# A change to a kernel

A Trainium2 kernel in Tile. Each change is traced through the code before it is run; then its result is given, and at the end why.

## The inputs

From the reference program:

~~~python
D_MODEL = 1024
BATCH = 1
SEQ = 256
DEPTH = 2
GRID_W = 64
CTX_LEN = 256
N_MIXERS = 2
N_ATT_LAYERS = (DEPTH + 1) // 2
N_SSM_LAYERS = DEPTH // 2
ATT_HEADS = 16
ATT_KV_HEADS = 4
HEAD_DIM = 64
ATT_GROUP = ATT_HEADS // ATT_KV_HEADS
ATT_DIM = ATT_HEADS * HEAD_DIM
ATT_IN_DIM = ATT_DIM + 2 * ATT_KV_HEADS * HEAD_DIM
WINDOW = 128
BLOCK = 128
SPAN = BLOCK + 2 * WINDOW
ROPE_BASE = 10000.0
ROPE_AXIS_DIM = HEAD_DIM // 2
SSM_D_INNER = 2 * D_MODEL
SSM_HEAD_DIM = 64
SSM_HEADS = SSM_D_INNER // SSM_HEAD_DIM
SSM_GROUPS = 4
SSM_GROUP_HEADS = SSM_HEADS // SSM_GROUPS
SSM_STATE = 128
SSM_CONV_W = 5
SSM_CHUNK = 128
SSM_CONV_DIM = SSM_D_INNER + 2 * SSM_GROUPS * SSM_STATE
SSM_IN_DIM = SSM_D_INNER + SSM_CONV_DIM + 2 * SSM_HEADS
SSM_NORM_GROUPS = SSM_GROUPS
FF_DIM = 4 * D_MODEL
N_MOD = 6
ALPHA = (2.0 * DEPTH) ** 0.25
BETA = (8.0 * DEPTH) ** -0.25
LN_EPS = 1e-5
RMS_EPS = 1e-5
NEG_INF = -1e30
kernel_name = 'hybrid_swa_ssd_flow_backbone'
def setup_inputs(seed: int = 0) -> dict:
    key = jax.random.key(seed)
    ks = jax.random.split(key, 24)
    f = jnp.float32
    d = D_MODEL
    def nrm(k, shape, scale):
        return jax.random.normal(k, shape, f) * scale
    dt0 = jnp.exp(jax.random.uniform(ks[15], (N_SSM_LAYERS, 2, SSM_HEADS), f, math.log(1e-3), math.log(1e-1)))
    return {
        'x': nrm(ks[0], (BATCH, SEQ, d), 1.0),
        'c': nrm(ks[1], (BATCH, d), 1.0),
        'ctx': nrm(ks[2], (BATCH, CTX_LEN, d), 1.0),
        'c_ctx': nrm(ks[3], (d,), 1.0),
        'w_mod': nrm(ks[4], (DEPTH, d, N_MOD * d), 0.5 * d ** -0.5),
        'b_mod': nrm(ks[5], (DEPTH, N_MOD * d), 0.02),
        'ln_mix_g': 1.0 + nrm(ks[6], (DEPTH, d), 0.02),
        'ln_mix_b': nrm(ks[7], (DEPTH, d), 0.02),
        'ln_ff_g': 1.0 + nrm(ks[8], (DEPTH, d), 0.02),
        'ln_ff_b': nrm(ks[9], (DEPTH, d), 0.02),
        'att_w_in': nrm(ks[10], (N_ATT_LAYERS, d, ATT_IN_DIM), d ** -0.5),
        'att_w_out': nrm(ks[11], (N_ATT_LAYERS, ATT_DIM, d), BETA * ATT_DIM ** -0.5),
        'att_sink': nrm(ks[12], (N_ATT_LAYERS, ATT_HEADS), 0.5),
        'ssm_w_in': nrm(ks[13], (N_SSM_LAYERS, d, SSM_IN_DIM), d ** -0.5),
        'ssm_conv_w': nrm(ks[14], (N_SSM_LAYERS, SSM_CONV_W, SSM_CONV_DIM), SSM_CONV_W ** -0.5),
        'ssm_conv_b': nrm(ks[16], (N_SSM_LAYERS, SSM_CONV_DIM), 0.02),
        'ssm_dt_bias': dt0 + jnp.log(-jnp.expm1(-dt0)),
        'ssm_a_log': jnp.log(jax.random.uniform(ks[17], (N_SSM_LAYERS, 2, SSM_HEADS), f, 1.0, 16.0)),
        'ssm_d': 1.0 + nrm(ks[18], (N_SSM_LAYERS, SSM_HEADS), 0.1),
        'ssm_norm_g': 1.0 + nrm(ks[19], (N_SSM_LAYERS, SSM_D_INNER), 0.02),
        'ssm_w_out': nrm(ks[20], (N_SSM_LAYERS, SSM_D_INNER, d), BETA * SSM_D_INNER ** -0.5),
        'ff_w1': nrm(ks[21], (DEPTH, d, FF_DIM), d ** -0.5),
        'ff_w2': nrm(ks[22], (DEPTH, FF_DIM, d), BETA * FF_DIM ** -0.5),
    }
def setup_inputs(seed=0):
    import zlib
    import numpy as np
    out = dict(_drawn_inputs(seed))
    spreads = {}
    factors = {'ctx': 5.478,
     'b_mod': 3.136,
     'att_sink': 64.0,
     'ssm_conv_b': 8.0,
     'ssm_d': 8.0,
     'ssm_norm_g': 36.208}
    for name, (base, spread) in spreads.items():
        noise = np.random.default_rng([zlib.crc32(name.encode()), seed]).standard_normal(out[name].shape)
        drawn = base * np.exp(spread * noise) if base else spread * noise
        out[name] = __import__('jax').numpy.asarray(drawn.astype(out[name].dtype))
    for name, factor in factors.items():
        out[name] = (out[name] * factor).astype(out[name].dtype)
    return out
~~~

## The kernel

This version passes the check below. Parts that the changes do not touch are left out, as marked.

~~~python
from contextlib import ExitStack
import numpy as np
import concourse.bass as bass
import concourse.tile as tile
from concourse import mybir
F32 = mybir.dt.float32
F32R = mybir.dt.float32r
BF16 = mybir.dt.bfloat16
AF = mybir.ActivationFunctionType
ALU = mybir.AluOpType
AX = mybir.AxisListType
PSUM = bass.MemoryType.PSUM
DRAM = bass.MemoryType.DRAM
ALPHA = 4.0 ** 0.25
EPS = 1e-5
LAG = 3
VEC = {}
_o = 0
for _n, _w in (("bmod", 96), ("mixg", 16), ("mixb", 16), ("ffg", 16), ("ffb", 16), ("convw", 120),
               ("convb", 24), ("normg", 16), ("dskip", 16), ("dtb", 1), ("alog", 1), ("sink", 16), ("c", 16)):
    VEC[_n] = (_o, _o + _w)
    _o += _w
NVEC = _o
CON = {}
# ... lines 25 to 28 left out
NCON = _o
NU = 102
NZ = 6
class Net:
    def __init__(self, tc, aps):
        self.tc, self.nc, self.a = tc, tc.nc, aps
        self.raw, self.wready, self.wpos, self.wout = None, {}, 0, 0
    def emit_w(self, n, halves=None):
        nc = self.nc
        half = n % 2
        if half == 0:
            self.raw = self.wraw.tile([128, 2048], F32, tag="raw", name=f"raw{n}")
# ... lines 41 to 43 left out
        if halves is None:
            wh = self.wsp.tile([128, 1024], F32R, tag="wh", name=f"wh{n}")
            wl = self.wsp.tile([128, 1024], F32R, tag="wl", name=f"wl{n}")
            self.wready[n] = (wh, wl)
            halves = [(wh[:, 0:512], wl[:, 0:512]), (wh[:, 512:1024], wl[:, 512:1024])]
        for q, (h, l) in enumerate(halves):
            c = slice(512 * q, 512 * q + 512)
            nc.scalar.copy(h, src[:, c])
            nc.vector.tensor_sub(l, src[:, c], h.bitcast(F32))
    def next_w(self, ahead=2):
        n = self.wout
        self.wout += 1
        while self.wpos < min(2 * NU, n + 1 + ahead):
            self.emit_w(self.wpos)
            self.wpos += 1
        wh, wl = self.wready.pop(n)
        return wh.rearrange("p (k c) -> p k c", c=128), wl.rearrange("p (k c) -> p k c", c=128)
    def gemm(self, ps, w, ah, al, c0, c1, ks=range(8)):
        mm = self.nc.tensor.matmul
        wh, wl = w
        for k in ks:
            mm(ps, wh[:, k, :], ah[k][:, c0:c1], start=(k == 0), stop=False)
            mm(ps, wh[:, k, :], al[k][:, c0:c1], start=False, stop=False)
            mm(ps, wl[:, k, :], ah[k][:, c0:c1], start=False, stop=(k == 7))
    def bank(self, tag, name, shape=(128, 512)):
        return self.ps.tile(list(shape), F32, tag=tag, name=name, bufs=dict(mm=4, aux=3, md=1)[tag])
    def vec(self, n):
        return self.vecs[:, VEC[n][0]:VEC[n][1]]
    def mods_mm(self, ps, k, wm):
        n = wm.shape[1] // 4
        for j in range(4):
            self.nc.tensor.matmul(ps[32 * j:32 * j + 32, 0:n], self.cs[:, k, :], wm[:, j * n:(j + 1) * n],
                                  start=(k == 0), stop=(k == 7))
    def mods_out(self, i, ps, n, cuts):
        nc = self.nc
        m4 = self.tmp.tile([128, 256], F32, tag="t1", name="m4")[:, :n]
        nc.scalar.copy(m4, ps[:, 0:n])
        q = n // 128
        pt = ps[:, 256:512]
        for c in range(q):
            nc.tensor.transpose(pt[:, c * 128:(c + 1) * 128], m4[:, c * 128:(c + 1) * 128], self.ident)
        ptv = pt[:, :n].rearrange("p (c j r) -> p j c r", c=q, j=4)
        for j0, w, t in cuts:
            bm = self.vec("bmod")[:, i * 48 + t:i * 48 + t + w]
            for v in range(2):
                nc.vector.tensor_tensor(self.mT[i][:, v, t:t + w].rearrange("p (j c) -> p j c", c=q),
                                        ptv[:, j0:j0 + w // q, :, v], bm.rearrange("p (j c) -> p j c", c=q),
                                        op=ALU.add)
            if 8 <= t < 16 or t == 32:
                nc.vector.tensor_scalar(self.mT[i][:, :, t:t + w], self.mT[i][:, :, t:t + w], 1.0, None, op0=ALU.add)
    def mods_load(self, i, b, k):
        wm = self.wm.tile([128, 1024], F32, tag="wm", name=f"wm{i}{b}{k}")
        self.nc.sync.dma_start(wm, self.a["w_mod"][i, b, :, k, :])
        return wm
    def mods(self, i, b, loaded=()):
        ps = self.bank("md", f"mod{i}{b}")
        for k in range(8):
            wm = loaded[k] if k < len(loaded) else self.mods_load(i, b, k)
            self.mods_mm(ps, k, wm)
            yield
        self.mods_out(i, ps, 256, [(0, 8, 8 * b)])
        yield
    def run(self, gen):
        for _ in gen:
            pass
    def affine(self, name, gv, bv, streams, scale, shift):
        nc = self.nc
        t = self.cst.tile([128, 6, 8], F32, name=name)
        for s in streams:
            nc.gpsimd.tensor_mul(t[:, 2 * s, :], gv, scale[:, s, :])
            nc.gpsimd.tensor_mul(t[:, 2 * s + 1, :], bv, scale[:, s, :])
            nc.gpsimd.tensor_add(t[:, 2 * s + 1, :], t[:, 2 * s + 1, :], shift[:, s, :])
        nc.gpsimd.tensor_scalar(t[:, 4, :], gv, ALPHA, 0.0, op0=ALU.mult, op1=ALU.add)
        nc.gpsimd.tensor_scalar(t[:, 5, :], bv, ALPHA, 0.0, op0=ALU.mult, op1=ALU.add)
        return t
    def split_u(self, s, k, src, sc, sh, uh, ul):
        nc = self.nc
        c = slice(256 * s, 256 * s + 256)
        nc.scalar.activation(uh[k][:, c], src, AF.Identity, bias=sh, scale=sc)
        t = self.tmp.tile([128, 256], F32, tag="t1", name="ut")
        nc.vector.tensor_scalar(t, src, sc, sh, op0=ALU.mult, op1=ALU.add)
        nc.vector.tensor_sub(ul[k][:, c], t, uh[k][:, c].bitcast(F32))
    def new_act(self, nm, n=8):
        return ([self.act.tile([128, 512], F32R, tag="ah", name=f"{nm}h{k}") for k in range(n)],
                [self.act.tile([128, 512], F32R, tag="al", name=f"{nm}l{k}") for k in range(n)])
    def pilot(self, s, bank):
        nc = self.nc
        p = bank[:, 256:512]
        for m in range(4):
            nc.tensor.matmul(p[32 * m:32 * m + 32, :], self.ones, self.X[s][:, m, :], start=True, stop=True)
        sm = self.tmp.tile([128, 256], F32, tag="t1", name="pil")
        nc.scalar.activation(sm, p, AF.Copy, scale=2.0)
        nc.tensor.matmul(p, self.avg, sm, start=True, stop=True)
        for h in range(4):
            x = self.X[s][:, 2 * h:2 * h + 2, :]
            nc.vector.tensor_tensor(x, x, p.unsqueeze(1).broadcast_to([128, 2, 256]), op=ALU.subtract)
    def stats(self, s, bank, m, n):
        nc = self.nc
        x = self.X[s][:, m:m + n, :]
        sq = self.t2.tile([128, 2, 256], F32, tag="t2", name=f"sq{m}")[:, :n, :]
        nc.scalar.activation(sq, x, AF.Square)
        for v, src in ((0, x), (64, sq)):
            for i in range(n):
                j = v + 32 * ((m + i) % 2)
                nc.tensor.matmul(bank[j:j + 32, 0:256], self.ones, src[:, i, :], start=(m + i < 2), stop=(m + i >= 6))
    def colsum(self, ps, src, ms):
        for m in ms:
            j = 32 * (m % 4)
            self.nc.tensor.matmul(ps[j:j + 32, :256], self.ones, src[:, m - ms[0], :], start=(m < 4), stop=(m >= 4))
    def spread(self, ps, nm):
        nc = self.nc
        sm = self.tmp.tile([128, 256], F32, tag="t1", name=f"{nm}s")
        nc.scalar.copy(sm, ps[:, :256])
        b = self.bank("aux", f"{nm}b")
        nc.tensor.matmul(b[:, :256], self.avg, sm, start=True, stop=True)
        return b[:, :256]
    def rstd(self, ps, nm, scale, eps):
        nc = self.nc
        sm = self.tmp.tile([128, 256], F32, tag="t1", name=f"{nm}s")
# ... lines 163 to 166 left out
        r = self.tmp.tile([128, 2], F32, tag="r2", name=f"{nm}r")
        nc.scalar.activation(r, t[:, 0:2], AF.Sqrt, bias=eps, scale=scale)
        nc.vector.reciprocal(r, r)
        d = self.tmp.tile([128, 256], F32, tag="t1", name=f"{nm}d")
# ... lines 171 to 176 left out
    def ln_ahead(self, s, nm, bank, X):
        nc = self.nc
        sm = self.tmp.tile([128, 256], F32, tag="t1", name=f"{nm}s")
# ... lines 180 to 185 left out
        r = self.tmp.tile([128, 2], F32, tag="r2", name=f"{nm}r")
# ... lines 187 to 190 left out
        d = self.tmp.tile([128, 256], F32, tag="t1", name=f"{nm}d")
# ... lines 192 to 202 left out
    def ln_joint(self, s, nm, mps, X):
        nc = self.nc
        mu = self.spread(mps, nm + "m")
        vps = self.bank("aux", f"{nm}v")
        for q in range(4):
            xs = X[:, 2 * q:2 * q + 2, :]
            nc.vector.tensor_tensor(xs, xs, mu.unsqueeze(1).broadcast_to([128, 2, 256]), op=ALU.subtract)
            sq = self.t2.tile([128, 2, 256], F32, tag="t2", name=f"{nm}q")
            nc.scalar.activation(sq, xs, AF.Square)
            self.colsum(vps, sq, range(2 * q, 2 * q + 2))
        return self.rstd(vps, nm + "w", 1.0, self.eps)
    def ln(self, s, nm, bank, aff, uh, ul, X, out=None, ahead=False):
        nc = self.nc
        rs = (self.ln_ahead if ahead else self.ln_joint)(s, nm, bank, X)
        for q in range(4):
            xs = X[:, 2 * q:2 * q + 2, :]
            nc.vector.tensor_tensor(xs, xs, rs.unsqueeze(1).broadcast_to([128, 2, 256]), op=ALU.mult)
            for k in (2 * q, 2 * q + 1):
                if out is not None:
                    g, b = (v[:, k:k + 1] for v in aff)
                    if k in (3, 7):
                        nc.vector.tensor_scalar(X[:, k, :], X[:, k, :], g, b, op0=ALU.mult, op1=ALU.add)
                    elif k in (1, 5):
                        nc.gpsimd.tensor_scalar(X[:, k, :], X[:, k, :], g, b, op0=ALU.mult, op1=ALU.add)
                    else:
                        nc.scalar.activation(X[:, k, :], X[:, k, :], AF.Identity, scale=g, bias=b)
                    continue
                self.split_u(s, k, X[:, k, :], aff[:, 2 * s, k:k + 1], aff[:, 2 * s + 1, k:k + 1], uh, ul)
                nc.gpsimd.tensor_scalar(X[:, k, :], X[:, k, :], aff[:, 4, k:k + 1], aff[:, 5, k:k + 1],
                                        op0=ALU.mult, op1=ALU.add)
            if out is not None:
                nc.sync.dma_start(out[:, 2 * q:2 * q + 2, :], xs)
    def proj(self, nm, ah, al, g, streams, lag, sums, off=0):
        nc = self.nc
        ws = {}
        for t in range(8 + (lag if len(streams) > 1 else 0)):
            for s in streams[::-1]:
                m = t - (lag if s == 1 else 0)
                if not 0 <= m < 8:
                    continue
                if m not in ws:
                    ws[m] = self.next_w()
                ps = self.bank("mm", f"{nm}{s}{m}")[:, :256]
                self.gemm(ps, ws[m], ah, al, 256 * s + off, 256 * s + off + 256)
                x = self.X[s][:, m, :]
                nc.vector.scalar_tensor_tensor(x, ps, g[:, s, m:m + 1], x, op0=ALU.mult, op1=ALU.add)
                if sums is not None and len(streams) > 1:
                    if m % 4 == 3:
                        if m == 3:
                            sums[s] = self.bank("aux", f"{nm}sum{s}")
                        self.colsum(sums[s], self.X[s][:, m - 3:m + 1, :], range(m - 3, m + 1))
                elif sums is not None:
                    if m == 3:
                        sums[s] = self.bank("aux", f"{nm}sum{s}")
                        self.pilot(s, sums[s])
                        self.stats(s, sums[s], 0, 2)
                        self.stats(s, sums[s], 2, 2)
                    elif m == 5:
                        self.stats(s, sums[s], 4, 2)
                    elif m > 5:
                        self.stats(s, sums[s], m, 1)
                yield s, m
    def proj_joint(self, nm, ah, al, g):
        nc = self.nc
        for m in range(8):
            w = self.next_w()
            ps = self.bank("mm", f"{nm}{m}")
            self.gemm(ps, w, ah, al, 0, 512)
            for s in range(2):
                x = self.X[s][:, m, :]
                nc.vector.scalar_tensor_tensor(x, ps[:, 256 * s:256 * s + 256], g[:, s, m:m + 1], x,
                                               op0=ALU.mult, op1=ALU.add)
            yield m
    def hidden(self, ps, c0, c1, fh, fl):
        nc = self.nc
        n = c1 - c0
        r = self.fp.tile(list(fh.shape), F32, tag="r", name="r")
        nc.scalar.activation(r[:, :n], ps, AF.Relu)
        nc.scalar.activation(fh[:, c0:c1], r[:, :n], AF.Square)
        q = self.fp.tile(list(fh.shape), F32, tag="q", name="q")
        nc.vector.tensor_mul(q[:, :n], r[:, :n], r[:, :n])
        nc.vector.tensor_sub(fl[:, c0:c1], q[:, :n], fh[:, c0:c1].bitcast(F32))
    def ff(self, nm, uh, ul, g, streams, sums, mid=None):
        joint = len(streams) > 1
        for c in range(4):
            fs = {}
            def hid(m, ss):
                if m not in fs:
                    fs[m] = (self.next_w(),
                             self.fp.tile([128, 256 * len(streams)], F32R, tag="fh", name=f"{nm}fh{m}"),
                             self.fp.tile([128, 256 * len(streams)], F32R, tag="fl", name=f"{nm}fl{m}"))
                w, fh, fl = fs[m]
                c0, c1 = 256 * ss[0], 256 * ss[-1] + 256
                ps = self.bank("mm", f"{nm}a{m}")[:, :c1 - c0]
                self.gemm(ps, w, uh, ul, c0, c1)
                self.hidden(ps, c0, c1, fh, fl)
            if joint and c == 0:
                for t in range(8 + LAG):
                    if t >= LAG:
                        hid(t - LAG, [1])
                    if t < 8:
                        hid(t, [0])
                    yield
            else:
                for m in range(8):
                    hid(m, streams)
                    yield
            fh = [fs[m][1] for m in range(8)]
            fl = [fs[m][2] for m in range(8)]
            if c < 3 and joint:
                for m in self.proj_joint(f"{nm}b{c}", fh, fl, g):
                    yield
            else:
                for s, m in self.proj(f"{nm}b{c}", fh, fl, g, streams, LAG, sums if c == 3 else None):
                    if c == 3 and m == 7 and mid is not None:
                        mid(s)
                    yield
    def rope(self, dst, src):
        nc = self.nc
        t = self.aq.tile([128, 256], F32, tag="rt", name="rt", bufs=1)
        nc.vector.tensor_mul(dst, src, self.cos)
        nc.vector.stream_shuffle(t, src, [(i + 16) % 32 for i in range(32)])
        nc.vector.tensor_mul(t, t, self.sin)
        nc.vector.tensor_add(dst, dst, t)
    def kdup(self, hi, lo, g, src):
        nc = self.nc
        a = g % 2
        for b in (a, 1 - a):
            nc.scalar.copy(hi[64 * b:64 * b + 64, g, :], src)
        for b in range(2):
            nc.vector.tensor_sub(lo[64 * b:64 * b + 64, g, :], src, hi[64 * a:64 * a + 64, g, :].bitcast(F32))
    def qsplit(self, e, o, src):
        nc = self.nc
        nc.scalar.copy(e[0:64], src[0:64])
        nc.scalar.copy(o[64:128], src[64:128])
        nc.vector.tensor_sub(e[64:128], src[0:64], e[0:64].bitcast(F32))
        nc.vector.tensor_sub(o[0:64], src[64:128], o[64:128].bitcast(F32))
    def scores(self, p, t, q):
# ... lines 341 to 344 left out
        P = [self.ap.tile([128, 512], F32, tag="P", name=f"P{p}{t}{a}", bufs=4) for a in range(2)]
        T = 1 if t < 2 else 2
        mx = self.ap.tile([128, 2, 8], F32, tag="st", name=f"st{p}{t}")
# ... lines 348 to 387 left out
    def mix(self, p, t, P):
        nc = self.nc
        g = p // 2
        PT = [self.ap.tile([128, 512], F32, tag="PT", name=f"PT{p}{t}{a}", bufs=3) for a in range(2)]
        for a in range(2):
            pt = self.bank("aux", f"pt{p}{t}{a}")
            for c in range(4):
                o = c if t < 2 else 2 * (c % 2) + c // 2
                nc.tensor.transpose(pt[:, o * 128:o * 128 + 128], P[a][:, c * 128:c * 128 + 128], self.ident)
            nc.scalar.copy(PT[a], pt)
        n, keys = (128, range(4)) if t < 2 else (256, range(2, 4))
        po = self.bank("aux", f"o{p}{t}")[:, :n]
        for i, kt in enumerate(keys):
            for a in range(2):
                nc.tensor.matmul(po[64 * a:64 * a + 64, :], self.V[:, kt, g * 64:g * 64 + 64],
                                 PT[a][:, i * n:i * n + n], start=(i == 0), stop=(i == len(keys) - 1))
        c = slice(t * 128, t * 128 + n)
        nc.scalar.copy(self.oh[p][:, c], po)
        nc.vector.tensor_sub(self.ol[p][:, c], po, self.oh[p][:, c].bitcast(F32))
    def kv_tiles(self):
        nc = self.nc
        self.krh = self.ap1.tile([128, 4, 256], F32R, name="krh")
        self.krl = self.ap1.tile([128, 4, 256], F32R, name="krl")
        self.kph = self.ap1.tile([128, 4, 256], F32R, name="kph")
        self.kpl = self.ap1.tile([128, 4, 256], F32R, name="kpl")
        self.V = self.ap1.tile([128, 4, 256], F32, name="V")
        self.sink8 = self.ap1.tile([128, 16], F32, name="sink8")
    def v_gemm(self, banks, vs, uh, ul, ks):
        mm = self.nc.tensor.matmul
        for i in range(2):
            for k in ks:
                wh, wl = (w[:, 256 * (k % 2):256 * (k % 2) + 256] for w in vs[k // 2])
                for t in range(2):
                    ps = banks[i][:, 256 * t:256 * t + 256]
                    c = slice((2 * i + t) * 128, (2 * i + t) * 128 + 128)
                    mm(ps, uh[k][:, c], wh, start=(k == 0 and t == 0), stop=False)
                    mm(ps, ul[k][:, c], wh, start=False, stop=False)
                    mm(ps, uh[k][:, c], wl, start=False, stop=(k == 7 and t == 1))
    def kv_start(self, uh, ul):
# ... lines 427 to 443 left out
        for h in range(4):
            if h < 3:
                next(quarter)
            if h < 2:
                next(quarter)
            for t in range(4):
                self.gemm(bs[t], ws[2 * (t % 2) + t // 2], uh, ul, 0, 512, range(2 * h, 2 * h + 2))
# ... lines 451 to 459 left out
    def k_rope(self, ps):
        kr = self.aq.tile([128, 256], F32, tag="kr", name="kr")
        self.rope(kr, ps[:, 0:256])
        return kr
    def k_parts(self, g, ps, kr):
        c = slice(64 * (g % 2), 64 * (g % 2) + 64)
        self.kdup(self.kph, self.kpl, g, ps[c, 256:512])
        self.kdup(self.krh, self.krl, g, kr[c, :])
    def attention(self, uh, ul, filler, k0, kr, k1, q1):
        qs = self.qs
        pend = []
        for p in range(8):
            q = qs.pop(p)
            for t in range(3):
                P = self.scores(p, t, q)
                pend.append((p, t, P))
                if p == 0 and t == 0:
                    qf = self.q_gemm(2, uh, ul, "aux")
# ... lines 478 to 480 left out
                if p == 0 and t == 1:
                    self.k_parts(2, k1, kr)
                    self.k_parts(3, k1, kr)
                for _ in range(2):
                    next(filler, None)
                if len(pend) > 1:
                    self.mix(*pend.pop(0))
                if t == 0 and p < 6:
# ... lines 489 to 493 left out
    def q_gemm(self, p, uh, ul, tag):
        w = self.next_w()
        ps = self.bank(tag, f"q{p}")
        self.gemm(ps, w, uh, ul, 0, 512)
        qf = self.ap.tile([128, 512], F32, tag="qf", name=f"qf{p}", bufs=1)
        self.nc.scalar.copy(qf, ps)
        return qf
    def q_parts(self, p, ps):
        qe = self.aq.tile([128, 512], F32R, tag="qe", name=f"qe{p}", bufs=3)
        qo = self.aq.tile([128, 512], F32R, tag="qo", name=f"qo{p}", bufs=3)
        re = self.aq.tile([128, 256], F32R, tag="re", name=f"re{p}", bufs=3)
        ro = self.aq.tile([128, 256], F32R, tag="ro", name=f"ro{p}", bufs=3)
        self.qsplit(qe, qo, ps)
        qr = self.aq.tile([128, 256], F32, tag="kr", name=f"qr{p}")
        self.rope(qr, ps[:, 0:256])
        self.qsplit(re, ro, qr)
        return qe, qo, re, ro
    def setup(self, ctx):
        tc, nc, a = self.tc, self.nc, self.a
        self.ctx = ctx
        pool = lambda n, b, **k: ctx.enter_context(tc.tile_pool(name=n, bufs=b, **k))
        self.cst = pool("cst", 1)
        self.xp = pool("xp", 1)
        self.act = pool("act", 16)
# ... lines 518 to 520 left out
        self.ps = pool("ps", 4, space=PSUM)
        self.vecs = self.cst.tile([128, NVEC], F32, name="vecs")
        nc.scalar.dma_start(self.vecs, a["vecs"])
        self.con = self.cst.tile([128, 512], F32, name="con")
        self.X = [self.xp.tile([128, 8, 256], F32, name=f"X{s}") for s in range(2)]
# ... lines 526 to 528 left out
        self.cs = self.cst.tile([128, 8, 32], F32, name="cs")
        nc.vector.memset(self.cs, 0.0)
        nc.scalar.activation(self.cs[:, :, 0:2], self.vec("c").rearrange("p (k v) -> p k v", v=2), AF.Silu)
        self.mT = [self.cst.tile([128, 2, 48], F32, name=f"mT{i}") for i in range(2)]
        self.ones = self.cst.tile([128, 32], F32, name="ones")
        nc.vector.memset(self.ones, 1.0)
        self.avg = self.cst.tile([128, 128], F32, name="avg")
        nc.vector.memset(self.avg, 1.0 / (32 * 1024))
        self.sel = self.cst.tile([128, 2], F32, name="sel")
# ... lines 538 to 540 left out
        self.eps = self.cst.tile([128, 1], F32, name="eps")
        nc.vector.memset(self.eps, EPS)
        self.identb = self.cst.tile([128, 128], BF16, name="identb")
        self.maskb = self.cst.tile([128, 256], BF16, name="maskb")
    def layer0(self):
        tc, nc, a = self.tc, self.nc, self.a
        con = self.rot = self.xp.tile([128, 512], F32, name="con0")
        self.cos, self.sin = con[:, 0:256], con[:, 256:512]
        mT = self.mT[0]
        uh, ul = self.new_act("u0")
        def quarters():
            for h in range(4):
                ps = self.bank("md", f"mod0{h}")
                for k in range(0, 8, 2):
                    wm = self.st.tile([128, 2, 512], F32, tag="wm0", name=f"wm0{h}{k}", bufs=4)
                    nc.sync.dma_start(wm, a["w_mod0"][h, :, k:k + 2, :])
                    for kk in range(2):
                        self.mods_mm(ps, k + kk, wm[:, kk, :])
                for s in range(2):
                    nc.sync.dma_start(self.X[s][:, 2 * h:2 * h + 2, :], a["xT"][s, :, 2 * h:2 * h + 2, :])
                if h == 2:
                    mask = self.st.tile([128, 256], F32, tag="mask", name="mask", bufs=1)
                    nc.sync.dma_start(self.con[:, 128:], a["con"][:, 128:512])
                    nc.sync.dma_start(con, a["con"][:, 512:1024])
                    nc.sync.dma_start(mask, a["con"][:, 1024:])
                    nc.gpsimd.tensor_copy(self.identb, self.ident)
                    nc.gpsimd.tensor_copy(self.maskb, mask)
                yield
                self.mods_out(0, ps, 128, [(0, 2, 2 * h), (2, 2, 8 + 2 * h)])
                for k in range(2 * h, 2 * h + 2):
                    for s in range(2):
                        x = self.X[s][:, k, :]
                        self.split_u(s, k, x, mT[:, s, 8 + k:9 + k], mT[:, s, k:k + 1], uh, ul)
                        nc.gpsimd.tensor_scalar(x, x, ALPHA, 0.0, op0=ALU.mult, op1=ALU.add)
                yield
        self.quarters = quarters()
        nc.scalar.dma_start(self.con[:, 0:128], a["con"][:, 0:128])
        oh, ol = self.new_act("o")
        self.oh, self.ol = oh, ol
        filler = self.chain(*[self.mods(0, b) for b in range(2, 6)], *[self.mods(1, b) for b in range(2)])
        sums = {}
        with tc.tile_pool(name="wm", bufs=2) as self.wm:
            with tc.tile_pool(name="att1", bufs=1) as self.ap1:
                self.kv_tiles()
                with tc.tile_pool(name="attq", bufs=2) as self.aq:
                    with tc.tile_pool(name="st", bufs=2) as self.st:
                        kq = self.kv_start(uh, ul)
                    with tc.tile_pool(name="att", bufs=2) as self.ap:
                        self.attention(uh, ul, filler, *kq)
            u2h, u2l = self.new_act("u1")
            with tc.tile_pool(name="t2", bufs=2) as self.t2:
                self.run(filler)
                warm = self.tmp.tile([128, 2], F32, tag="r2", name="warm")
                nc.scalar.copy(warm[:, 0:1], oh[7][:, 511:512].bitcast(F32))
                nc.scalar.activation(warm[:, 0:1], self.eps, AF.Sqrt)
                for s, m in self.proj("ao", oh, ol, mT[:, :, 16:24], (0, 1), LAG, sums):
                    if m == 7:
                        if s == 0:
                            aff = self.affine("affm0", self.vec("mixg")[:, 0:8], self.vec("mixb")[:, 0:8], (0, 1),
                                              mT[:, :, 32:40], mT[:, :, 24:32])
                        self.ln(s, f"lm0{s}", sums[s], aff, u2h, u2l, self.X[s])
                        if s == 0:
                            self.run(self.mods(1, 2))
        self.zp = self.ctx.enter_context(tc.tile_pool(name="zp", bufs=1))
        with tc.tile_pool(name="fp", bufs=2) as fp, tc.tile_pool(name="t2b", bufs=2) as self.t2, \
                tc.tile_pool(name="wm1", bufs=2) as self.wm:
            self.fp = _Multi(tc, fp, dict(fh=9, fl=9, r=2, q=2))
            self.u3 = None
            state = {}
            def mid(s):
                if "aff" not in state:
                    state["aff"] = self.affine("afff0", self.vec("ffg")[:, 0:8], self.vec("ffb")[:, 0:8], (0, 1),
                                               self.mT[1][:, :, 8:16], self.mT[1][:, :, 0:8])
                    self.u3 = self.new_act("u2")
                self.ln(s, f"lf0{s}", sums[s], state["aff"], self.u3[0], self.u3[1], self.X[s])
                self.run(self.mods(1, 3 + s))
            self.run(self.ff("f0", u2h, u2l, mT[:, :, 40:48], (0, 1), sums, mid))
    def conv(self, ps, ct, n, out):
        nc = self.nc
        y = self.sp.tile([128, 512], F32, tag="cy", name=f"cy{ct}")[:, :256 * n]
        cw = lambda k: self.vec("convw")[:, 24 * k + ct:24 * k + ct + 1]
        nc.scalar.activation(y, ps, AF.Identity, bias=self.vec("convb")[:, ct:ct + 1], scale=cw(2))
        yv = y.rearrange("p (s l) -> p s l", l=256)
        pv = ps.rearrange("p (s l) -> p s l", l=256)
        for k, d in ((0, -2), (1, -1), (3, 1), (4, 2)):
            lo, hi = max(0, -d), 256 - max(0, d)
            o = yv[:, :, lo:hi]
            nc.vector.scalar_tensor_tensor(o, pv[:, :, lo + d:hi + d], cw(k), o, op0=ALU.mult, op1=ALU.add)
        t = self.sp.tile([128, 512], F32, tag="ct", name=f"ct{ct}")[:, :256 * n]
        nc.scalar.activation(t, y, AF.Tanh, scale=0.5)
        for i, o in enumerate(out):
            c = slice(256 * i, 256 * i + 256)
            nc.vector.scalar_tensor_tensor(o, t[:, c], 1.0, y[:, c], op0=ALU.add, op1=ALU.mult)
    def xl(self):
        self.nxl += 1
        return self.X[1][:, self.nxl % 8, :]
    def dt_chain(self, uh, ul):
        nc, tc = self.nc, self.tc
        mm = nc.tensor.matmul
        wr = self.wraw.tile([128, 2048], F32, tag="raw", name="wdt")[:, :512]
        nc.sync.dma_start(wr, self.a["wdt"].rearrange("p k c -> p (k c)"))
        wh = self.wsp.tile([128, 1024], F32R, tag="wh", name="wdth")[:, :512]
        wl = self.wsp.tile([128, 1024], F32R, tag="wl", name="wdtl")[:, :512]
# ... lines 644 to 646 left out
        ps = self.bank("mm", "dt")[:64, :]
# ... lines 648 to 650 left out
        den, one = self.sp.tile([128, 256], F32, tag="xc", name="dden"), self.rot[:, :256]
        for s in range(2):
            nc.vector.tensor_scalar(x[64 * s:64 * s + 64], ps[:, 256 * s:256 * s + 256], self.vec("dtb")[:64], None,
                                    op0=ALU.add)
        st(e, x, -1.0, x, op0=ALU.mult, op1=ALU.max)
        nc.scalar.activation(e, e, AF.Exp, scale=-1.0)
        nc.vector.tensor_scalar(den, e, 2.0, None, op0=ALU.add)
        nc.vector.reciprocal(den, den)
        nc.vector.tensor_mul(e, e, den)
# ... lines 660 to 677 left out
        eQ = self.sp.tile([128, 256], F32, tag="xc", name="deQ")
# ... lines 679 to 687 left out
    def z_tile(self, j, uh, ul):
        nc = self.nc
        w = self.next_w()
        ps = self.bank("mm", f"z{j}")[:, :256]
        self.gemm(ps, w, uh, ul, 0, 256)
        z = self.zp.tile([128, 256], F32, tag="z", name=f"z{j}", bufs=6)
        t = self.rot[:, 256:512]
        nc.scalar.activation(t, ps, AF.Tanh, scale=0.5)
        nc.vector.scalar_tensor_tensor(z, t, 1.0, ps, op0=ALU.add, op1=ALU.mult)
        self.zs[j] = z
    def ssm_in(self, g, uh, ul):
# ... lines 699 to 701 left out
        G = self.G[g] = {}
        B = sp.tile([128, 512], F32, tag="B", name=f"B{g}")
        C = G["C"] = sp.tile([128, 256], F32, tag="C", name=f"C{g}")
        w = self.next_w()
        ps = self.bank("mm", f"B{g}")
# ... lines 707 to 710 left out
        ps = self.bank("mm", f"C{g}")[:, :256]
# ... lines 712 to 715 left out
        G["xt"] = [sp.tile([128, 2, 512], F32, tag=f"xt{d}", name=f"xt{g}{d}") for d in range(2)]
        xw = [sp.tile([128, 2, 512], F32, tag=f"xw{d}", name=f"xw{g}{d}") for d in range(2)]
        Bt = sp.tile([128, 2, 128], F32, tag="Bt", name=f"Bt{g}")
        for j in range(4):
# ... lines 720 to 723 left out
            xc = sp.tile([128, 256], F32, tag="xc", name=f"xc{g}{j}")
# ... lines 725 to 742 left out
            if j == 0:
# ... lines 744 to 746 left out
                cf = G["cb0"] = sp.tile([128, 384], F32, tag="cf", name=f"cf{g}")
                cb = G["cb1"] = sp.tile([128, 384], F32, tag="cb", name=f"cb{g}")
# ... lines 749 to 762 left out
        for d in range(2):
# ... lines 764 to 766 left out
            S = sp.tile([128, 512], F32, tag=f"S{d}", name=f"S{g}{d}")
# ... lines 768 to 770 left out
    def ssd(self, g, yh, yl):
# ... lines 772 to 774 left out
        G = self.G[g]
        ys = []
        rps = self.bank("aux", f"rms{g}")
        for j in range(4):
            M, Cs = [], []
            for d in range(2):
                r = 32 * d + 8 * g + 2 * j
                A = sp.tile([128, 2, 256], F32, tag="A", name=f"A{g}{j}{d}")
                E = sp.tile([128, 2, 256], F32, tag="E", name=f"E{g}{j}{d}")
                nc.sync.dma_start(A, self.dq[0, r:r + 2, :].partition_broadcast(128))
                nc.sync.dma_start(E, self.dq[1, r:r + 2, :].partition_broadcast(128))
                W = sp.tile([128, 2, 384], F32, tag="W", name=f"W{g}{j}{d}")
# ... lines 787 to 810 left out
            sq = self.tmp.tile([128, 256], F32, tag="t1", name="ysq")
# ... lines 812 to 816 left out
        for j in range(4):
# ... lines 818 to 822 left out
            nc.vector.tensor_sub(L, y, H.bitcast(F32))
        yield
    def weave(self, a, b, per=1):
        for _ in a:
            for _ in range(per):
                next(b, None)
        for _ in b:
            pass
    def layer1(self):
        tc, nc, a = self.tc, self.nc, self.a
        uh, ul = self.u3
        mT = self.mT[1]
        yh, yl = self.new_act("y")
        self.zs, self.G, self.nxl = {}, {}, 0
        self.eps4 = self.cst.tile([128, 1], F32, name="eps4")
        nc.vector.memset(self.eps4, 4 * EPS)
        self.dsk = self.cst.tile([128, 16], F32, name="dsk")
        nc.gpsimd.tensor_scalar(self.dsk, self.vec("dskip"), 0.5, 0.0, op0=ALU.mult, op1=ALU.add)
        self.sT = self.cst.tile([128, 2, 192], F32, name="sT")
        self.aneg = self.cst.tile([128, 1], F32, name="aneg")
        nc.scalar.activation(self.aneg, self.vec("alog"), AF.Exp)
        with tc.tile_pool(name="dq", bufs=1, space=DRAM) as dqp:
            dq = dqp.tile([2, 64, 256], F32, name="dq")
            self.dq = dq
            with tc.tile_pool(name="sp", bufs=2) as sp:
# ... lines 848 to 851 left out
                self.dt_chain(uh, ul)
                self.run(self.ssm_in(0, uh, ul))
                for g in range(1, 4):
                    self.weave(self.ssd(g - 1, yh, yl), self.ssm_in(g, uh, ul))
                gm = mT[:, :, 16:24]
                self.weave(self.ssd(3, yh, yl), self.proj("so0", yh, yl, gm, (0,), 0, None))
        aff = self.affine("affm1", self.vec("mixg")[:, 8:16], self.vec("mixb")[:, 8:16], (0,),
                          mT[:, :, 32:40], mT[:, :, 24:32])
        u4h, u4l = self.new_act("u4")
        sums = {}
        with tc.tile_pool(name="t2c", bufs=2) as self.t2, tc.tile_pool(name="wm2", bufs=8) as self.wm, \
                tc.tile_pool(name="fp1", bufs=2) as fp:
            wm = []
            for s, m in self.proj("so1", yh, yl, gm, (0,), 0, sums, off=256):
                wm.append(self.mods_load(1, 5, m))
            self.ln(0, "lm1", sums[0], aff, u4h, u4l, self.X[0], ahead=True)
            self.run(self.mods(1, 5, wm))
            self.fp = _Multi(tc, fp, dict(fh=9, fl=9, r=2, q=2))
            self.run(self.ff("f1", u4h, u4l, mT[:, :, 40:48], (0,), sums))
            self.ln(0, "lf1", sums[0], (self.vec("ffg")[:, 8:16], self.vec("ffb")[:, 8:16]), None, None, self.X[0],
                    out=a["out"], ahead=True)
    def chain(self, *gs):
        for g in gs:
            yield from g
class _Multi:
    def __init__(self, tc, pool, bufs):
        self.pool, self.bufs = pool, bufs
    def tile(self, shape, dt, tag, name):
        return self.pool.tile(shape, dt, tag=tag, name=name, bufs=self.bufs[tag])
def units(w):
    k, n = w.shape
    return w.reshape(8, 128, n // 256, 2, 128).transpose(2, 1, 3, 0, 4).reshape(n // 256, 128, 2048)
def layout(i):
    f = np.float32
    x, ctx = np.asarray(i["x"]), np.asarray(i["ctx"])
    i = {k: np.asarray(v) for k, v in i.items()}
    xT = np.stack([t[0].T.reshape(8, 128, 256).transpose(1, 0, 2) for t in (x, ctx)])
    win = i["att_w_in"][0]
    wv = win[:, 1280:].reshape(8, 128, 256).transpose(1, 0, 2).reshape(1, 128, 2048)
    down = lambda w: [units(w[c * 1024:(c + 1) * 1024]) for c in range(w.shape[0] // 1024)]
    sin = i["ssm_w_in"][0]
    z, xs, B, C = sin[:, :2048], sin[:, 2048:4096], sin[:, 4096:4608], sin[:, 4608:5120]
    ff = lambda l: [w for c in range(4) for w in (units(i["ff_w1"][l][:, c * 1024:(c + 1) * 1024]),
                                                 units(i["ff_w2"][l][c * 1024:(c + 1) * 1024]))]
    tiles = [z[:, :128 * NZ]]
    for g in range(4):
        tiles += [B[:, g * 128:(g + 1) * 128], C[:, g * 128:(g + 1) * 128], xs[:, g * 512:(g + 1) * 512],
                  z[:, max(g * 512, 128 * NZ):(g + 1) * 512]]
    wall = np.concatenate(
        [units(win[:, 1024:1280]), units(win[:, :256]), wv, units(win[:, 256:1024])] + down(i["att_w_out"][0]) + ff(0)
        + [units(np.concatenate(tiles, axis=1))] + down(i["ssm_w_out"][0]) + ff(1))
    col = lambda v: v.reshape(-1, 128).T
    pad = lambda v: np.concatenate([v, np.zeros((128 - len(v), 1), f)])
    vecs = np.concatenate(
        [col(i["b_mod"]), col(i["ln_mix_g"]), col(i["ln_mix_b"]), col(i["ln_ff_g"]), col(i["ln_ff_b"]),
         col(i["ssm_conv_w"][0]), col(i["ssm_conv_b"][0]), col(i["ssm_norm_g"][0]),
         col(np.repeat(i["ssm_d"][0], 64)),
         pad(i["ssm_dt_bias"].reshape(64, 1)), np.tile(i["ssm_a_log"].reshape(64, 1), (2, 1)),
         np.broadcast_to(i["att_sink"][0], (128, 16)),
         np.stack([i["c"][0], i["c_ctx"]]).reshape(2, 8, 128).transpose(2, 1, 0).reshape(128, 16)], axis=1)
    wm = i["w_mod"].reshape(2, 8, 128, 6, 1024).transpose(0, 3, 2, 1, 4)
    wm0 = np.concatenate([wm[0, 0].reshape(128, 8, 4, 256), wm[0, 1].reshape(128, 8, 4, 256)], axis=-1)
    wm0 = wm0.transpose(2, 0, 1, 3)
    wdt = sin[:, 5120:].reshape(8, 128, 64).transpose(1, 0, 2)
    return {"xT": xT, "wall": wall, "vecs": vecs, "w_mod": wm, "w_mod0": wm0, "wdt": wdt, "con": consts()}
def consts():
    f = np.float32
    p = np.arange(128)
    inv = (f(10000.0) ** (-np.arange(0, 32, 2, dtype=f) / f(32))).astype(f)
    tok = np.arange(256)
    ang = np.where((p[:, None] % 64) < 32, (tok // 64)[None, :], (tok % 64)[None, :]).astype(f) * inv[p % 16][:, None]
    sgn = np.where(p % 32 < 16, -1.0, 1.0)[:, None]
    i, j = p[:, None], p[None, :]
    m0 = np.where(j + 128 - i > 128, -8e30, 0.0)
    m1 = np.where(i + 128 - j > 128, -8e30, 0.0)
    return np.concatenate([np.eye(128), 0.125 * (j >= i), np.full((128, 128), 0.125), 0.125 * (i >= j),
                           np.cos(ang.astype(np.float64)), sgn * np.sin(ang.astype(np.float64)), m0, m1], axis=1).astype(f)
def kernel(**inputs):
    from contextlib import ExitStack
    import concourse.bacc as bacc
    from concourse.bass_utils import run_bass_kernel_spmd
    arrays = {k: np.ascontiguousarray(v) for k, v in layout(inputs).items()}
    nc = bacc.Bacc("TRN2", target_bir_lowering=False, num_devices=1)
    aps = {k: nc.dram_tensor(f"in_{k}", v.shape, F32, kind="ExternalInput").ap() for k, v in arrays.items()}
    aps["out"] = nc.dram_tensor("out_0_dram", (128, 8, 256), F32, kind="ExternalOutput").ap()
    with tile.TileContext(nc) as tc, ExitStack() as ctx:
        net = Net(tc, aps)
        net.setup(ctx)
# ... lines 940 to 945 left out
~~~

## The check

Each version is built for the chip and then run in the instruction-level simulator with its race detector on. The run must end, and the outputs must be finite and agree with the reference within bounds. A version can fail by a data race, a semaphore race, a deadlock, NaN or inf, wrong values, a read of memory that it has not written, or a refusal by the build. The simulator fills memory that was never written with NaN and refuses most reads of bytes that still belong to an earlier tile. Tile gives a tile its slot at its first write; tiles of one tag take their slots in the order in which the code first writes them, while other ready work may be reordered; a deadlock over slots is found when the kernel is built.

## Change 1, to the kernel above

~~~diff
--- before.py
+++ after.py
@@ -74,7 +74,7 @@
         for j in range(4):
             self.nc.tensor.matmul(ps[32 * j:32 * j + 32, 0:n], self.cs[:, k, :], wm[:, j * n:(j + 1) * n],
                                   start=(k == 0), stop=(k == 7))
-    def mods_out(self, i, ps, n, cuts):
+    def mods_out(self, i, ps, n, cuts, streams=(0, 1)):
         nc = self.nc
         m4 = self.tmp.tile([128, 256], F32, tag="t1", name="m4")[:, :n]
         nc.scalar.copy(m4, ps[:, 0:n])
@@ -85,12 +85,13 @@
         ptv = pt[:, :n].rearrange("p (c j r) -> p j c r", c=q, j=4)
         for j0, w, t in cuts:
             bm = self.vec("bmod")[:, i * 48 + t:i * 48 + t + w]
-            for v in range(2):
+            for v in streams:
                 nc.vector.tensor_tensor(self.mT[i][:, v, t:t + w].rearrange("p (j c) -> p j c", c=q),
                                         ptv[:, j0:j0 + w // q, :, v], bm.rearrange("p (j c) -> p j c", c=q),
                                         op=ALU.add)
             if 8 <= t < 16 or t == 32:
-                nc.vector.tensor_scalar(self.mT[i][:, :, t:t + w], self.mT[i][:, :, t:t + w], 1.0, None, op0=ALU.add)
+                m = self.mT[i][:, streams[0]:streams[-1] + 1, t:t + w]
+                nc.vector.tensor_scalar(m, m, 1.0, None, op0=ALU.add)
     def mods_load(self, i, b, k):
         wm = self.wm.tile([128, 1024], F32, tag="wm", name=f"wm{i}{b}{k}")
         self.nc.sync.dma_start(wm, self.a["w_mod"][i, b, :, k, :])
@@ -102,6 +103,25 @@
             self.mods_mm(ps, k, wm)
             yield
         self.mods_out(i, ps, 256, [(0, 8, 8 * b)])
+        yield
+    def mods_sums(self, i, b, streams):
+        nc = self.nc
+        acc = [self.fm.tile([128, 1024], F32, tag=f"ma{s}", name=f"ma{i}{b}{s}") for s in streams]
+        for k in range(8):
+            wm = self.mods_load(i, b, k)
+            for s, t in zip(streams, acc):
+                c = self.cs[:, k, s:s + 1]
+                if k == 0:
+                    nc.vector.tensor_scalar(t, wm, c, None, op0=ALU.mult)
+                else:
+                    nc.vector.scalar_tensor_tensor(t, wm, c, t, op0=ALU.mult, op1=ALU.add)
+                yield
+        ps = self.bank("md", f"mod{i}{b}")
+        for j in range(4):
+            for n, s in enumerate(streams):
+                nc.tensor.matmul(ps[32 * j:32 * j + 32, 0:256], self.unit[:, s, :], acc[n][:, 256 * j:256 * j + 256],
+                                 start=(n == 0), stop=(n == len(streams) - 1))
+        self.mods_out(i, ps, 256, [(0, 8, 8 * b)], streams)
         yield
     def run(self, gen):
         for _ in gen:
@@ -481,7 +501,7 @@
                 if p == 0 and t == 1:
                     self.k_parts(2, k1, kr)
                     self.k_parts(3, k1, kr)
-                for _ in range(2):
+                for _ in range(1 + (t == 1)):
                     next(filler, None)
                 if len(pend) > 1:
                     self.mix(*pend.pop(0))
@@ -530,6 +550,10 @@
         nc.vector.memset(self.cs, 0.0)
         nc.scalar.activation(self.cs[:, :, 0:2], self.vec("c").rearrange("p (k v) -> p k v", v=2), AF.Silu)
         self.mT = [self.cst.tile([128, 2, 48], F32, name=f"mT{i}") for i in range(2)]
+        self.unit = self.cst.tile([128, 2, 32], F32, name="unit")
+        nc.gpsimd.memset(self.unit, 0.0)
+        for s in range(2):
+            nc.gpsimd.memset(self.unit[:, s, s:s + 1], 1.0)
         self.ones = self.cst.tile([128, 32], F32, name="ones")
         nc.vector.memset(self.ones, 1.0)
         self.avg = self.cst.tile([128, 128], F32, name="avg")
@@ -577,7 +601,7 @@
         nc.scalar.dma_start(self.con[:, 0:128], a["con"][:, 0:128])
         oh, ol = self.new_act("o")
         self.oh, self.ol = oh, ol
-        filler = self.chain(*[self.mods(0, b) for b in range(2, 6)], *[self.mods(1, b) for b in range(2)])
+        filler = self.chain(*[self.mods(0, b) for b in range(2, 5)])
         sums = {}
         with tc.tile_pool(name="wm", bufs=2) as self.wm:
             with tc.tile_pool(name="att1", bufs=1) as self.ap1:
@@ -599,11 +623,9 @@
                             aff = self.affine("affm0", self.vec("mixg")[:, 0:8], self.vec("mixb")[:, 0:8], (0, 1),
                                               mT[:, :, 32:40], mT[:, :, 24:32])
                         self.ln(s, f"lm0{s}", sums[s], aff, u2h, u2l, self.X[s])
-                        if s == 0:
-                            self.run(self.mods(1, 2))
         self.zp = self.ctx.enter_context(tc.tile_pool(name="zp", bufs=1))
         with tc.tile_pool(name="fp", bufs=2) as fp, tc.tile_pool(name="t2b", bufs=2) as self.t2, \
-                tc.tile_pool(name="wm1", bufs=2) as self.wm:
+                tc.tile_pool(name="fm", bufs=1) as self.fm, tc.tile_pool(name="wm1", bufs=2) as self.wm:
             self.fp = _Multi(tc, fp, dict(fh=9, fl=9, r=2, q=2))
             self.u3 = None
             state = {}
@@ -613,8 +635,12 @@
                                                self.mT[1][:, :, 8:16], self.mT[1][:, :, 0:8])
                     self.u3 = self.new_act("u2")
                 self.ln(s, f"lf0{s}", sums[s], state["aff"], self.u3[0], self.u3[1], self.X[s])
-                self.run(self.mods(1, 3 + s))
-            self.run(self.ff("f0", u2h, u2l, mT[:, :, 40:48], (0, 1), sums, mid))
+            sums_of = self.chain(self.mods_sums(0, 5, (0, 1)), self.mods_sums(1, 0, (0, 1)),
+                                 self.mods_sums(1, 1, (0, 1)), *[self.mods_sums(1, b, (0,)) for b in range(2, 6)])
+            for n, _ in enumerate(self.ff("f0", u2h, u2l, mT[:, :, 40:48], (0, 1), sums, mid)):
+                for _ in range(0 if n < 3 else 2):
+                    next(sums_of, None)
+            self.run(sums_of)
     def conv(self, ps, ct, n, out):
         nc = self.nc
         y = self.sp.tile([128, 512], F32, tag="cy", name=f"cy{ct}")[:, :256 * n]
@@ -859,13 +885,9 @@
                           mT[:, :, 32:40], mT[:, :, 24:32])
         u4h, u4l = self.new_act("u4")
         sums = {}
-        with tc.tile_pool(name="t2c", bufs=2) as self.t2, tc.tile_pool(name="wm2", bufs=8) as self.wm, \
-                tc.tile_pool(name="fp1", bufs=2) as fp:
-            wm = []
-            for s, m in self.proj("so1", yh, yl, gm, (0,), 0, sums, off=256):
-                wm.append(self.mods_load(1, 5, m))
+        with tc.tile_pool(name="t2c", bufs=2) as self.t2, tc.tile_pool(name="fp1", bufs=2) as fp:
+            self.run(self.proj("so1", yh, yl, gm, (0,), 0, sums, off=256))
             self.ln(0, "lm1", sums[0], aff, u4h, u4l, self.X[0], ahead=True)
-            self.run(self.mods(1, 5, wm))
             self.fp = _Multi(tc, fp, dict(fh=9, fl=9, r=2, q=2))
             self.run(self.ff("f1", u4h, u4l, mT[:, :, 40:48], (0,), sums))
             self.ln(0, "lf1", sums[0], (self.vec("ffg")[:, 8:16], self.vec("ffb")[:, 8:16]), None, None, self.X[0],
@@ -931,7 +953,7 @@
     import concourse.bacc as bacc
     from concourse.bass_utils import run_bass_kernel_spmd
     arrays = {k: np.ascontiguousarray(v) for k, v in layout(inputs).items()}
-    nc = bacc.Bacc("TRN2", target_bir_lowering=False, num_devices=1)
+    nc = bacc.Bacc("TRN2", target_bir_lowering=False, num_devices=1, dynamic_dma_scratch_size=8192)
     aps = {k: nc.dram_tensor(f"in_{k}", v.shape, F32, kind="ExternalInput").ap() for k, v in arrays.items()}
     aps["out"] = nc.dram_tensor("out_0_dram", (128, 8, 256), F32, kind="ExternalOutput").ap()
     with tile.TileContext(nc) as tc, ExitStack() as ctx:
~~~

### Trace

1. The hunks in order.
 - `mods_out` gains `streams`. It limits which `v` of `mT[i]` is written and slices the +1.
 - `mods_sums` is new. It uses tags `ma0`/`ma1` in pool `fm`, DMA tiles of tag `wm`, one `md` bank, and `self.unit`.
 - Attention pulls the filler `1 + (t == 1)` times per t.
 - `setup` adds `unit` [128, 2, 32] in `cst`.
 - The filler shrinks to `mods(0, 2..4)`.
 - `mods(1, 2)` is removed after the first layer norm.
 - Pool `fm` (bufs=1) joins the feed-forward scope.
 - `mid` loses its `mods(1, 3 + s)`. The `ff` loop drives `sums_of`, two pulls per yield from n = 3, then drains it.
 - Layer 1 loses pool `wm2` and block 5's loads.
 - The DMA scratch becomes 8192 bytes.

2. `mods_out`. With the default, `range(2)` and `(0, 1)` agree, and the slice `0:2` equals the old `:`. With `(0,)` the slice is `0:1`, so only written columns get the +1. The in-place `tensor_scalar` has identical input and output addresses. This closes on `m = self.mT[i][:, streams[0]:streams[-1] + 1, t:t + w]`.

3. Is the arithmetic of `mods_sums` right? `t` becomes the sum over k of `wm * cs[:, k, s]`, per partition. `cs` columns 0:2 hold the Silu values, and `c` is a [128, 1] pointer scalar in fp32, which VectorE accepts. The matmul with `unit[:, s, :]` sums the partitions into row s of a 32-row quadrant and adds zero to the other rows. For two streams, n = 0 has `start` and n = 1 has `stop`, both on the same quadrant and columns, so they accumulate. For `(0,)` a single matmul has both flags. Each j addresses its own quadrant, so one group's start does not clear another's bits: the Trainium skill's PSUM page gives the zero region as bank times written quadrants. `mods_out` then reads the 128 rows, all written, and transposes into columns 256:512 of the bank. Row 32j + v of the old layout is kept. Values close.

4. `unit`. A GpSimd memset of the whole tile precedes the two ones columns. The two writes overlap in one tile, and the matmul reads the tile later; Tile tracks these dependencies. The operand is in SBUF, so it is legal for GpSimd. Closed.

5. Does the attention filler finish in time? It has 3 blocks of 9 yields, 27 in all. The pulls per p are 1 + 2 + 1 = 4, and 8 p give 32. Even otherwise, `self.run(filler)` stands before `self.proj("ao", ...)`, which reads columns 16:24, and `affine`, which reads 24:40. Blocks 2, 3 and 4 cover 16:40. Closed. Columns 40:48 of `mT[0]`, formerly block 5 of this filler, are now written only by `mods_sums(0, 5, (0, 1))`.

6. When does `mods_sums(0, 5)` reach `mods_out`? Its `yield` in the k loop stands inside `for s, t in zip(streams, acc)`, so two streams give two yields per k. Pull 1 does k = 0, s = 0; pull 2 does k = 0, s = 1; pull 9 does k = 4, s = 0; pull 16 does k = 7, s = 1 and stops at the yield. The bank, the matmuls and `self.mods_out(...)` run only in pull 17.

7. When does `ff` first read the gate? `streams` is (0, 1), so `joint` is true. For c = 0 the loop is `for t in range(8 + LAG)` with LAG = 3, one yield per t: 11 yields, n = 0 to 10. `hid` does not use `g`. Then `proj_joint("f0b0", ...)` starts with m = 0: gemm, then `nc.vector.scalar_tensor_tensor(x, ps[...], g[:, s, m:m + 1], x, ...)` for s = 0 and 1, and only then `yield m`, which is n = 11.

8. How many pulls precede that read? `for _ in range(0 if n < 3 else 2)` gives nothing at n = 0, 1, 2, and two each at n = 3 to 10. That is 8 trips, 16 pulls. Control then goes back into `ff` and runs m = 0 before pull 17, which comes in the body for n = 11. So `g[:, s, 0:1]`, which is `mT[0][:, s, 40:41]`, is read in program order before any write of it.

9. Could another line have written column 40 of `mT[0]`? `mods_out(0, ps, 128, [(0, 2, 2 * h), (2, 2, 8 + 2 * h)])` covers columns 0:16, and the filler covers 16:40. The +1 touches only its own block's columns. `setup` allocates `mT` with no memset on the printed lines; its left-out lines are elsewhere. Could scheduling move the write ahead? The write is traced after the read, so Tile records it as a write after a read and orders it behind. Every schedule reads first.

10. What does the read find? `mT` lies in `cst`, bufs=1, under its own name, in a pool opened first in `setup` and held for the whole kernel. The tile has a slot from its earlier writes, and its columns 40:48 are not bytes released by an earlier tile. They are never-written bytes, which the simulator fills with NaN. VectorE computes `ps * NaN + x`, so `X[s][:, 0, :]` becomes NaN for both streams. `stats`/`colsum` and the layer norm would then spread it over all features.

11. The m = 1 read comes after n = 11's pull 17, which writes all of 40:48, so only m = 0 is hit.

12. Later blocks. `sums_of` needs 3 × 17 + 4 × 9 = 87 pulls. `ff` yields 19 + 16 + 16 + 19 = 70 times, so 134 pulls are offered from n = 3 on. Blocks 0 and 1 of `mT[1]` finish at pull 51, during n = 28, and `mid` comes in the last `proj`, after n = 51. Its `affine` reads columns 0:16 on both streams, which are written. Layer 1 reads `mT[1]` blocks 2 to 5 only with streams `(0,)` on the printed lines.

13. Space. `fm` holds two [128, 1024] fp32 tiles, 8192 bytes per partition, and `unit` adds 256. The scratch is given as 8192; a full total cannot be formed with pools left out. `ma0` with bufs=1 is reused across blocks after its matmuls have read it. The `md` bank is single and is released after `mods_out`. No cycle appears.

14. Weighing. One fault is certain on every schedule: the gate column 40 of layer 0 is consumed one pull before it is produced, by the count 16 against 17. It builds, since the tile has its slot and the operand is legal. The first sign in the run should be NaN arising from the first `proj_joint` tile, rather than a refused read of another tile's bytes. The neighbouring description, a read of unwritten memory, is the same event's cause and is the second choice.

Verdict before the run: it produces NaN or inf (chance of passing: 4 in 100).

### Result

The version read memory that it had not written, or went out of bounds.

~~~text
RuntimeError: Attempt to read data for sbuf tensor mT0_84 (id: 11) accessed memory that's uninitialized
~~~

## Trying a fix

Steps 6 to 10 found this fault. The message's uninitialized `mT0` is `self.mT[0]`, whose columns 40:48 are written at pull 17, while 16 pulls precede the gate read at m = 0. Starting the pulls one yield earlier supplies the missing pull.

~~~diff
--- before.py
+++ after.py
@@ -639,5 +639,5 @@
                                  self.mods_sums(1, 1, (0, 1)), *[self.mods_sums(1, b, (0,)) for b in range(2, 6)])
             for n, _ in enumerate(self.ff("f0", u2h, u2l, mT[:, :, 40:48], (0, 1), sums, mid)):
-                for _ in range(0 if n < 3 else 2):
+                for _ in range(0 if n < 2 else 2):
                     next(sums_of, None)
             self.run(sums_of)
~~~

Yields n = 2 to 10 now give 9 trips and 18 pulls, so pull 17 writes columns 40:48 before `proj_joint` reads column 40 on the way to n = 11. Pull 18 only begins block 0 of layer 1. All 87 pulls end at n = 45, before `mid`. No tile is added, so the space total is unchanged. The remaining risk is a later fault that the early stop hid, such as wrong values or a race in the new sums. Chance of passing: 90 in 100.

The patched version passed the check.

The run confirms that starting the pulls at n = 2 suffices; the patched version was not run on a chip. The patch cures the fault, since the write of columns 40:48 now comes before the gate read, at pull 17 in n = 10. It gives up no part of the change, but the margin is one pull. More pulls per trip between n = 3 and n = 10 would be another place to mend.

## Why change 1 failed

The rule comes from the code and the message: program order made the read precede the write, and Tile's tracked dependency keeps that order, so no schedule could supply the value in time.

In the original kernel `mods(0, 5)` sat in the filler, drained by `self.run(filler)` before layer 0's `proj`, so the gate was complete long before the feed-forward part.

On a chip (not run) the gate would take whatever bytes lay there, so the result would be wrong, not merely refused.

The trace in hindsight. The cause was reached, but the predicted first sign was wrong. Steps 6 to 8 decide it and hold.

Step 14, "should be NaN arising from the first `proj_joint` tile", is false: the run refused the read as uninitialized. Step 10's NaN in `X[s]` was likewise not reached.

Step 12, "19 + 16 + 16 + 19 = 70", is false: the last c has 8 + 16 = 24 yields, so `ff` yields 75 times, and "134 pulls" should be 72 trips of two, 144. The conclusion stands, since 87 are needed.

The result settles that no left-out line writes the bytes of that gate first. Step 13 left space open; the run of this version shows that the build accepted it, and the patched version passed with the same tiles.

To carry over. When work that produces a value is moved into a generator pulled inside another loop, count the pulls given before the consumer's first read, and count the pull that runs the code after the last inner `yield`.
